# A change to a kernel

A Trainium2 kernel in Tile for eight cores. Each change is traced through the code before it is run; then its result is given, and at the end why.

## The inputs

From the reference program:

~~~python
D_MODEL = 1024
BATCH = 1
SEQ = 1024
DEPTH = 1
CHUNK = 64
Q_BLOCK = 128
A_HEADS = 8
A_HEAD_DIM = D_MODEL // 16
A_WIDTH = A_HEADS * A_HEAD_DIM
POOL_WINDOWS = (2, 4, 8, 16)
POOL_GROUPS = len(POOL_WINDOWS)
POOL_WIDTH = D_MODEL // 4
POOL_GROUP_DIM = POOL_WIDTH // POOL_GROUPS
CONV_WIDTH = D_MODEL // 4
CONV_K = 3
N_BRANCH = 3
MIX_WIDTH = A_WIDTH + POOL_WIDTH + CONV_WIDTH
D_FF = 4 * D_MODEL
RMS_EPS = 1e-6
NEG_INF = -1e30
IN_COLS = 3 * A_WIDTH + A_HEADS + POOL_WIDTH + 3 * CONV_WIDTH + N_BRANCH * D_MODEL
kernel_name = 'hybrid_fox_pool_conv_block'
_drawn_inputs = setup_float32
def setup_float32(seed: int = 0) -> dict:
    key = jax.random.key(0)
    ks = jax.random.split(key, 20)
    def nrm(k, shape, std):
        return jax.random.normal(k, shape, jnp.float32) * std
    d = D_MODEL
    branch_row_scale = jnp.concatenate([
        jnp.full((A_WIDTH,), A_WIDTH ** -0.5, jnp.float32),
        jnp.full((POOL_WIDTH,), POOL_WIDTH ** -0.5, jnp.float32),
        jnp.full((CONV_WIDTH,), CONV_WIDTH ** -0.5, jnp.float32)])
    return {
        'x': nrm(ks[0], (BATCH, SEQ, d), 1.0),
        'c': nrm(ks[1], (BATCH, d), 1.0),
        'w_ada': nrm(ks[2], (DEPTH, d, 6 * d), 0.5 * d ** -0.5),
        'b_ada': nrm(ks[3], (DEPTH, 6 * d), 0.02),
        'g_mix_pre': 1.0 + nrm(ks[4], (DEPTH, d), 0.05),
        'g_mix_post': 1.0 + nrm(ks[5], (DEPTH, d), 0.05),
        'g_ff_pre': 1.0 + nrm(ks[6], (DEPTH, d), 0.05),
        'g_ff_post': 1.0 + nrm(ks[7], (DEPTH, d), 0.05),
        'w_in': nrm(ks[8], (DEPTH, d, IN_COLS), d ** -0.5),
        'b_f': 3.0 + nrm(ks[9], (DEPTH, A_HEADS), 0.1),
        'w_pool': nrm(ks[10], (DEPTH, POOL_GROUPS, POOL_GROUP_DIM, POOL_GROUP_DIM), POOL_GROUP_DIM ** -0.5),
        'pool_scale': 1.0 + nrm(ks[11], (DEPTH, POOL_WIDTH), 0.1),
        'conv_w': nrm(ks[12], (DEPTH, CONV_K, CONV_WIDTH), CONV_K ** -0.5),
        'w_branch': nrm(ks[13], (DEPTH, MIX_WIDTH, d), 1.0) * branch_row_scale[None, :, None],
        'w_out': nrm(ks[14], (DEPTH, d, d), d ** -0.5),
        'w_ff1': nrm(ks[15], (DEPTH, d, D_FF), d ** -0.5),
        'w_ff2': nrm(ks[16], (DEPTH, D_FF, d), D_FF ** -0.5),
    }
def setup_float32(seed=0):
    import zlib
    import numpy as np
    out = dict(_drawn_inputs(seed))
    spreads = {}
    factors = {'g_mix_post': 3.491,
     'g_ff_pre': 3.494,
     'g_ff_post': 4.117,
     'b_f': 64.0,
     'pool_scale': 3.445}
    for name, (base, spread) in spreads.items():
        noise = np.random.default_rng([zlib.crc32(name.encode()), seed]).standard_normal(out[name].shape)
        drawn = base * np.exp(spread * noise) if base else spread * noise
        out[name] = __import__('jax').numpy.asarray(drawn.astype(out[name].dtype))
    for name, factor in factors.items():
        out[name] = (out[name] * factor).astype(out[name].dtype)
    return out
def setup_inputs():
    return {k: jnp.asarray(v).astype(jnp.bfloat16) for k, v in setup_float32(0).items()}
~~~

## The kernel

This version passes the check below.

~~~python
import contextlib
import ml_dtypes
import numpy as np
import concourse.bass as bass
from concourse import mybir
from concourse.replica_groups import get_cc_xor_peer_info
BF = mybir.dt.bfloat16
F32 = mybir.dt.float32
ALU = mybir.AluOpType
ACT = mybir.ActivationFunctionType
ENG = mybir.EngineType
EPS = 1e-6
NEG = -1e30
NAT = 193
def input_shard_spec():
    cores = ("core_a", "core_b", "hbm")
    return {
        "c": (None, cores),
        "w_ada": (None, cores, None),
        "w_ff1": (None, None, "hbm"),
        "w_ff2": (None, "hbm", None),
    }
def _consts():
    bf = ml_dtypes.bfloat16
    i = np.arange(128)
    ident = np.eye(128, dtype=np.float32)
    mask_qk = np.where(i[None, :] > i[:, None], NEG, 0.0)
    mask_kq = mask_qk.T.copy()
    def shift(k):
        return (i[:, None] == i[None, :] - k).astype(np.float32), (i[:, None] == i[None, :] - k + 128).astype(np.float32)
    s1, s1x = shift(1)
    s2, s2x = shift(2)
    cb = np.concatenate([ident, mask_qk, mask_kq, s1, s2, s1x, s2x], axis=1).astype(bf)
    band = np.zeros((8, 128, 4, 128), np.float32)
    for h in range(8):
        w = (2, 4, 8, 16)[h // 2]
        d = i[None, :] - i[:, None]
        main = ((d >= 0) & (d < w)).astype(np.float32)
        cross = ((d + 128 >= 0) & (d + 128 < w)).astype(np.float32)
        band[h, :, 0] = main / w - ident
        band[h, :, 1] = cross / w
        first = main / np.minimum(i[None, :] + 1, w) - ident
        hi = first.astype(bf).astype(np.float32)
        band[h, :, 2] = hi
        band[h, :, 3] = first - hi
    cf = np.concatenate([np.triu(np.ones((128, 128), np.float32)), np.ones((128, 128), np.float32)], axis=1)
    return cb, cf, band.reshape(8, 128, 512).astype(bf)
def kernel(tc, ins, outs):
    nc = tc.nc
    G8 = [list(range(8))]
    cb_np, cf_np, band_np = _consts()
    d_cb = nc.inline_tensor(cb_np, name="c_cb")
    d_cf = nc.inline_tensor(cf_np, name="c_cf")
    d_band = nc.inline_tensor(band_np, name="c_band")
    x_d = ins["x"][0]
    w_in = ins["w_in"][0]
    w_in_v = w_in.rearrange("(t p) c -> p t c", p=128)
    w_ada = ins["w_ada"][0]
    wbr_v = ins["w_branch"][0].rearrange("(t p) c -> p t c", p=128)
    wout_v = ins["w_out"][0].rearrange("(t p) c -> p t c", p=128)
    wf1_v = ins["w_ff1"][0].rearrange("(t p) c -> p t c", p=128)
    wf2_v = ins["w_ff2"][0].rearrange("(t p) c -> p t c", p=128)
    out_d = outs[0][0]
    pe, dve, act, gp = nc.tensor, nc.vector, nc.scalar, nc.gpsimd
    with contextlib.ExitStack() as es:
        es.enter_context(nc.allow_non_contiguous_dma(reason="small parameter loads"))
        es.enter_context(nc.allow_low_precision(reason="bf16 matmul operands"))
        sb = es.enter_context(tc.sbuf_pool(name="sb", bufs=1))
        ps = es.enter_context(tc.psum_pool(name="ps", bufs=1))
        def pa(shape, dt=F32, nm="pa"):
            return ps.tile(shape, dt, name=nm, tag="a", bufs=3)
        def pq1(shape, dt=F32, nm="pq1"):
            return ps.tile(shape, dt, name=nm, tag="q", bufs=1)
        def pb(nm="pb"):
            return ps.tile([128, 1024], F32, name=nm, tag="b", bufs=2)
        free = []
        def exchange(out, in_, **kw):
            r = free.pop(0)
            inc = bc.remote_dma_broadcast_einops(out, in_, remote_sem=r, **kw)
            bc.wait_inc(r, inc, acquire=[out])
        def peer_of(arm, xor):
            p = get_cc_xor_peer_info(arm.logical, xor)
            return dict(pid=p.peer_pid, routing_id=p.peer_routing_id, dma_engine_mask=p.peer_dma_mask)
        def swap(cc, sem, out, in_):
            for arm in tc.SwitchCoreId([ENG.Pool], n=128):
                cc.remote_dma(out, in_, remote_sem=sem, **peer_of(arm, 1))
            cc.wait_inc(sem, 16, acquire=[out])
        ld = nc.sync.dma_start
        es.enter_context(tc.manual_schedule(engines={ENG.PE, ENG.Activation, ENG.DVE, ENG.Pool, ENG.SP}))
        apid = act.partition_id()
        xown = sb.tile([128, 1024], BF, name="xown")
        act.dma_start(out=xown[:], in_=x_d[bass.ds(apid * 128, 128), :])
        act.preload_act_table_set("natural_log_exp_and_others")
        ccol = sb.tile([128, 1], BF, name="ccol")
        ld(out=ccol[:], in_=ins["c"][0].rearrange("(p o) -> p o", o=1))
        wa1 = sb.tile([128, 2048], BF, name="wa1", tag="wa1")
        wa2 = sb.tile([128, 4096], BF, name="wa2", tag="wa2")
        ld(out=wa1[:, 0:1024], in_=w_ada[:, 0:1024])
        ld(out=wa1[:, 1024:2048], in_=w_ada[:, 1024:2048])
        xt = sb.tile([128, 8, 1024], BF, name="xt", tag="B")
        xv = x_d.rearrange("(t p) c -> p t c", p=128)
        ld(out=xt[:, 0], in_=xv[:, 0])
        ld(out=xt[:, 1], in_=xv[:, 1])
        cb = sb.tile([128, 7, 128], BF, name="cb")
        ld(out=cb[:, 0], in_=d_cb[:, 0:128])
        ident, mask_qk, mask_kq = cb[:, 0], cb[:, 1], cb[:, 2]
        vrow = sb.tile([80, 128], BF, name="vrow")
        gp.dma_start(out=vrow[0:48], in_=ins["b_ada"][0].rearrange("(j c) -> j c", c=128))
        for n, nm in enumerate(("g_mix_pre", "g_mix_post", "g_ff_pre", "g_ff_post")):
            gp.dma_start(out=vrow[48 + 8 * n : 56 + 8 * n], in_=ins[nm][0].rearrange("(t c) -> t c", c=128))
        ld(out=xt[:, 2], in_=xv[:, 2])
        ld(out=xt[:, 3], in_=xv[:, 3])
        pid = nc.sync.partition_id()
        hold = sb.tile([1, 2, 64], F32, name="hold")
        m1 = sb.tile([128, 16], F32, name="m1")
        m1m = sb.tile([128, 17], F32, name="m1m")
        ev1 = sb.tile([128, 8, 17], F32, name="ev1")
        ev2 = sb.tile([128, 8, 32], F32, name="ev2")
        pcr = sb.tile([128, 2, 8, 32], BF, name="pcr")
        grcv = sb.tile([128, 8, 3, 128], BF, name="grcv")
        rcv = sb.tile([128, 8, 64], BF, name="rcv")
        bc_block = tc.collective(replica_groups=G8, shared_outs=[ev1[:], ev2[:], pcr[:], grcv[:], rcv[:]], sems=6)
        bc = bc_block.__enter__()
        free += list(bc.sems)
        ones = sb.tile([128, 128], BF, name="ones")
        dve.memset(ones[:], 1.0)
        epsc = sb.tile([128, 2], F32, name="epsc")
        dve.memset(epsc[:, 0:1], EPS)
        dve.memset(epsc[:, 1:2], 4.0 * EPS)
        eps1, eps4 = epsc[:, 0:1], epsc[:, 1:2]
        wz = sb.tile([128, 512], BF, name="wz")
        dve.memset(wz[:], 0.0)
        def warm(n):
            p = pa([128, 512], F32, "warm")
            for _ in range(n):
                pe.matmul(p[:], lhsT=ones[:], rhs=wz[:], start=True, stop=True)
        def rsqrt(out, in_, bias):
            act.activation(out, in_, ACT.Ln, scale=1.0 / 1024, bias=bias)
            act.activation(out, out, ACT.Exp, scale=-0.5)
        th = sb.tile([128, 1], F32, name="th")
        act.activation(th[:], ccol[:], ACT.Exp, scale=-1.0)
        sc = sb.tile([128, 1], BF, name="sc")
        dve.tensor_scalar(th[:], th[:], 1.0, None, ALU.add)
        dve.reciprocal(th[:], th[:])
        dve.tensor_tensor(sc[:], th[:], ccol[:], ALU.mult)
        def mod_part(w, n, mine, every):
            p = pq1([128, n], F32, "pmod")
            for j in range(n):
                pe.matmul(p[:, j : j + 1], lhsT=w[:, j * 128 : j * 128 + 128], rhs=sc[:], start=True, stop=True)
            dve.tensor_copy(mine[:, 0:n], p[:])
            exchange(every[:], mine[:], repeat="R p f -> S p R f")
        warm(6)
        sqo = sb.tile([128, 1024], BF, name="sqo", tag="sq")
        act.activation(sqo[:], xown[:], ACT.Square, accum_out=m1m[:, 16:17])
        mod_part(wa1, 16, m1m, ev1)
        ld(out=hold[:, 0, 0:16], in_=m1m[0:1, 0:16])
        wn = sb.tile([128, 8, NAT], BF, name="wn")
        wqk = sb.tile([128, 8, 128], BF, name="wqk", tag="wqk")
        ld(out=wn[:, :, 0:64], in_=w_in_v[:, :, bass.ds(pid * 64 + 1024, 64)])
        ld(out=wn[:, :, 64:65], in_=w_in_v[:, :, bass.ds(pid + 1536, 1)])
        for n in range(4):
            ld(out=wn[:, :, 65 + 32 * n : 97 + 32 * n], in_=w_in_v[:, :, bass.ds(pid * 32 + 1544 + 256 * n, 32)])
        ld(out=xt[:, 4], in_=xv[:, 4])
        ld(out=wqk[:, :, 0:64], in_=w_in_v[:, :, bass.ds(pid * 64, 64)])
        ld(out=wqk[:, :, 64:128], in_=w_in_v[:, :, bass.ds(pid * 64 + 512, 64)])
        for i in range(5, 8):
            ld(out=xt[:, i], in_=xv[:, i])
        bfb = sb.tile([128, 1], BF, name="bfb")
        ld(out=bfb[:], in_=ins["b_f"][:, bass.ds(pid, 1)].broadcast_to([128, 1]))
        cwr = sb.tile([128, 3, 32], BF, name="cwr")
        ld(out=cwr[:], in_=ins["conv_w"][:, :, bass.ds(pid * 32, 32)].broadcast_to([128, 3, 32]))
        wg = sb.tile([128, 3, 8, 128], BF, name="wg", tag="wg")
        ld(out=wg[:, 1], in_=w_in_v[:, :, bass.ds(pid * 128 + 2568 + 1024, 128)])
        cf = sb.tile([128, 256], F32, name="cf")
        ld(out=cf[:], in_=d_cf[:, :])
        ld(out=cb[:, 1:7].rearrange("p a b -> p (a b)"), in_=d_cb[:, 128:896])
        ld(out=wg[:, 2], in_=w_in_v[:, :, bass.ds(pid * 128 + 2568 + 2048, 128)])
        band = sb.tile([128, 4, 128], BF, name="band")
        ld(out=band[:].rearrange("p a b -> p (a b)"), in_=d_band[bass.ds(pid, 1), :, :].rearrange("o p c -> p (o c)"))
        ld(out=wg[:, 0], in_=w_in_v[:, :, bass.ds(pid * 128 + 2568, 128)])
        wpl = sb.tile([128, 2, 128], BF, name="wpl")
        dve.memset(wpl[:], 0.0)
        for g in range(4):
            q = (g % 2) * 64
            ld(out=wpl[q : q + 64, g // 2, q : q + 64], in_=ins["w_pool"][0, g])
        psc = sb.tile([128, 2], BF, name="psc")
        ld(out=psc[:], in_=ins["pool_scale"][0].rearrange("(b p) -> p b", p=128))
        for i in range(4):
            ld(out=wa2[:, i * 1024 : i * 1024 + 1024], in_=w_ada[:, 2048 + i * 1024 : 3072 + i * 1024])
        wbr = sb.tile([128, 8, 1024], BF, name="wbr", tag="wbr")
        for t in (4, 5, 6, 7, 0, 1, 2, 3):
            ld(out=wbr[:, t], in_=wbr_v[:, t])
        wout = sb.tile([128, 8, 1024], BF, name="wout")
        for t in range(8):
            ld(out=wout[:, t], in_=wout_v[:, t])
        vT = sb.tile([128, 80], F32, name="vT")
        warm(5)
        pv = pq1([128, 80], BF, "pv")
        pe.transpose(pv[:], vrow[:], ident[0:80, 0:80])
        warm(4)
        QT = sb.tile([128, 1024], BF, name="QT", tag="qt")
        KT = sb.tile([128, 1024], BF, name="KT", tag="kt")
        V = sb.tile([128, 8, 65], BF, name="V")
        gp.memset(QT[64:128], 0.0)
        gp.memset(KT[64:128], 0.0)
        gp.memset(QT[64:67], 1.0)
        gp.memset(KT[96:98], 1.0)
        gp.memset(V[:, :, 64:65], 1.0)
        hT = sb.tile([128, 8, 1024], BF, name="hT", tag="D")
        ss = sb.tile([128, 8], F32, name="ss")
        dg = sb.tile([128, 8, 128], BF, name="dg")
        def diag(i, n):
            dve.tensor_tensor(dg[:, i : i + n], ident.unsqueeze(1).broadcast_to([128, n, 128]), ss[:, i : i + n].unsqueeze(2).broadcast_to([128, n, 128]), ALU.mult)
        def normT(out, i, t):
            pe.matmul(out, lhsT=xt[:, i, t * 128 : t * 128 + 128], rhs=dg[:, i], start=True, stop=True)
        def modulate(t, hf, p, eng):
            dst = hT[:, t, hf * 512 : hf * 512 + 512]
            if eng is act:
                act.activation(dst, p, ACT.Identity, scale=A1[:, t : t + 1], bias=B1[:, t : t + 1])
            else:
                dve.tensor_scalar(dst, p, A1[:, t : t + 1], B1[:, t : t + 1], ALU.mult, ALU.add)
        dve.tensor_copy(vT[:], pv[:])
        rsqrt(ss[:], ev1[:, :, 16], eps1)
        A1 = sb.tile([128, 8], F32, name="A1")
        B1 = m1[:, 0:8]
        dve.tensor_reduce(m1[:], ev1[:, :, 0:16].rearrange("p r j -> p j r"), mybir.AxisListType.X, ALU.add)
        diag(0, 4)
        dve.tensor_tensor(m1[:], m1[:], vT[:, 0:16], ALU.add)
        dve.scalar_tensor_tensor(A1[:], m1[:, 8:16], 1.0, vT[:, 48:56], ALU.add, ALU.mult)
        diag(4, 4)
        bb = [pb("pt0"), pb("pt1")]
        pbank = [bb[0][:, 0:512], bb[0][:, 512:1024], bb[1][:, 0:512], bb[1][:, 512:1024]]
        pbank += [pa([128, 512], F32, "pt")[:] for _ in range(3)] + [pq1([128, 512], F32, "pt")[:]]
        ORDER0 = (0, 2, 1, 3, 4, 5, 6, 7)
        for t in ORDER0:
            for i in range(4):
                normT(pbank[t][:, i * 128 : i * 128 + 128], i, t)
        for t in ORDER0:
            modulate(t, 0, pbank[t], act if t in (2, 3, 5, 7) else dve)
        fn = sb.tile([128, 8], F32, name="fn")
        up = sb.tile([128, 8, 32], BF, name="up")
        cu = sb.tile([128, 8, 32], F32, name="cu")
        cgb = sb.tile([128, 8, 32], F32, name="cgb")
        def z_nat(hf, order, ahead=None):
            pn = [pb(f"pn{b}")[:].rearrange("p (i c) -> p i c", i=2) for b in range(2)]
            for t in order:
                if ahead:
                    ahead(t)
                for b in range(2):
                    for i in range(2):
                        row = hf * 512 + (b * 2 + i) * 128
                        pe.matmul(pn[b][:, i, 0:NAT], lhsT=hT[:, t, row : row + 128], rhs=wn[:, t], start=t == 0, stop=t == 7)
            return pn
        def z_qk(hf):
            cols = slice(hf * 512, hf * 512 + 512)
            pq = pq1([128, 512], F32, "pqk")
            for t in range(8):
                pe.matmul(pq[:], lhsT=wqk[:, t], rhs=hT[:, t, cols], start=t == 0, stop=t == 7)
            return pq
        def qk_evac(hf, pq):
            cols = slice(hf * 512, hf * 512 + 512)
            act.mul(QT[0:64, cols], pq[0:64], 0.125)
            dve.tensor_copy(KT[0:64, cols], pq[64:128])
        def z_f(hf, pn):
            for b in range(2):
                i2 = slice(hf * 4 + b * 2, hf * 4 + b * 2 + 2)
                dve.tensor_scalar(fn[:, i2].unsqueeze(2), pn[b][:, :, 64:65], bfb[:], None, ALU.add)
        def z_evac(hf, pn):
            def on_act(b):
                i2 = slice(hf * 4 + b * 2, hf * 4 + b * 2 + 2)
                act.copy(V[:, i2, 0:64], pn[b][:, :, 0:64])
                act.copy(cgb[:, i2], pn[b][:, :, 129:161])
            def on_dve(b):
                i2 = slice(hf * 4 + b * 2, hf * 4 + b * 2 + 2)
                dve.tensor_copy(up[:, i2], pn[b][:, :, 65:97])
                dve.tensor_copy(cu[:, i2], pn[b][:, :, 97:129])
                dve.tensor_tensor(cu[:, i2], cu[:, i2], pn[b][:, :, 161:193], ALU.mult)
            on_act(0)
            on_dve(1)
            on_act(1)
            on_dve(0)
        pn = z_nat(0, ORDER0)
        def normT1(t):
            if t > 7:
                return
            p = pa([128, 512], F32, "pt")
            for i in range(4, 8):
                normT(p[:, (i - 4) * 128 : (i - 3) * 128], i, t)
            modulate(t, 1, p[:], act if t % 2 else dve)
        z_f(0, pn)
        z_evac(0, pn)
        pqk = z_qk(0)
        normT1(0)
        normT1(1)
        normT1(2)
        qk_evac(0, pqk)
        wf1 = [sb.tile([128, 8, 1024], BF, name=f"wf1_{n}", tag="BH"[n]) for n in range(2)]
        def load_f1(n):
            for t in range(8):
                ld(out=wf1[n][:, t], in_=wf1_v[:, t, n * 1024 : n * 1024 + 1024])
        load_f1(0)
        load_f1(1)
        pn = z_nat(1, range(8), lambda t: normT1(t + 3))
        fa = sb.tile([128, 8], F32, name="fa")
        sp = sb.tile([128, 16], F32, name="sp")
        dve.memset(sp[:, 8:9], 0.0)
        z_f(1, pn)
        act.activation(fa[:], fn[:], ACT.Abs)
        act.activation(fa[:], fa[:], ACT.Exp, scale=-1.0)
        act.activation(fa[:], fa[:], ACT.Ln, bias=1.0)
        dve.tensor_scalar(fn[:], fn[:], 0.0, None, ALU.min)
        dve.tensor_tensor(sp[:, 0:8], fa[:], fn[:], ALU.subtract)
        dve.tensor_tensor_scan(sp[:, 9:16], sp[:, 8:9].broadcast_to([128, 7]), sp[:, 0:7], 0.0, ALU.add, ALU.add)
        z_evac(1, pn)
        pqk = z_qk(1)
        gsnd = sb.tile([128, 3, 1024], BF, name="gsnd", tag="s6")
        def gate(n, hf, p, ts=range(8)):
            for t in ts:
                pe.matmul(p, lhsT=wg[:, n, t], rhs=hT[:, t, hf * 512 : hf * 512 + 512], start=t == 0, stop=t == 7)
            if ts[-1] == 7:
                act.activation(gsnd[:, n, hf * 512 : hf * 512 + 512], p, ACT.Tanh, scale=0.5)
        pcum = pa([128, 8], F32, "pcum")
        pe.matmul(pcum[:], lhsT=cf[:, 0:128], rhs=sp[:, 0:8], start=True, stop=False)
        pe.matmul(pcum[:], lhsT=cf[:, 128:256], rhs=sp[:, 8:16], start=False, stop=True)
        cum = sb.tile([128, 8], F32, name="cum")
        c3 = sb.tile([128, 8, 3], BF, name="c3")
        dve.tensor_copy(c3[:, :, 0], pcum[:])
        dve.tensor_tensor(cum[:], pcum[:], c3[:, :, 0], ALU.subtract)
        dve.tensor_copy(c3[:, :, 1], cum[:])
        dve.tensor_tensor(cum[:], cum[:], c3[:, :, 1], ALU.subtract)
        dve.tensor_copy(c3[:, :, 2], cum[:])
        qk_evac(1, pqk)
        gate(1, 0, pa([128, 512], F32, "pg")[:])
        for hf in range(2):
            prow = pa([128, 512], F32, "prow")
            for i in range(4):
                pe.matmul(prow[64:67, i * 128 : (i + 1) * 128], lhsT=c3[:, hf * 4 + i], rhs=ident, start=True, stop=True)
            if hf:
                act.copy(KT[64:67, 512:1024], prow[64:67])
            else:
                dve.tensor_copy(KT[64:67, 0:512], prow[64:67])
        m2m = sb.tile([128, 32], F32, name="m2m")
        mod_part(wa2, 32, m2m, ev2)
        gate(1, 1, pa([128, 512], F32, "pg")[:])
        cuk = sb.tile([128, 3, 8, 32], BF, name="cuk")
        for k in range(3):
            dve.tensor_tensor(cuk[:, k], cu[:], cwr[:, 2 - k : 3 - k].broadcast_to([128, 8, 32]), ALU.mult)
        pcs = sb.tile([128, 8, 2, 32], BF, name="pcs")
        pp = pq1([128, 2, 8, 32], F32, "pp")
        pe.matmul(pp[:, 0, 1:8], lhsT=band[:, 0], rhs=up[:, 1:8], start=True, stop=False)
        pe.matmul(pp[:, 0, 1:8], lhsT=band[:, 1], rhs=up[:, 0:7], start=False, stop=True)
        pe.matmul(pp[:, 0, 0], lhsT=band[:, 2], rhs=up[:, 0], start=True, stop=False)
        pe.matmul(pp[:, 0, 0], lhsT=band[:, 3], rhs=up[:, 0], start=False, stop=True)
        pe.matmul(pp[:, 1], lhsT=ident, rhs=cuk[:, 0], start=True, stop=False)
        for k in (1, 2):
            pe.matmul(pp[:, 1, 1:8], lhsT=cb[:, 4 + k], rhs=cuk[:, k, 0:7], start=False, stop=False)
        for k in (1, 2):
            pe.matmul(pp[:, 1], lhsT=cb[:, 2 + k], rhs=cuk[:, k], start=False, stop=k == 2)
        negm = sb.tile([128, 8], F32, name="negm")
        nm2 = sb.tile([128, 8, 2], BF, name="nm2")
        def s_max(i):
            n = (i + 1) * 128
            p = pa([128, 512], F32, "pS") if i < 4 else pb("pS")
            q = slice(i * 128, i * 128 + 128)
            for c0 in range(0, n, 512):
                c1 = min(n, c0 + 512)
                pe.matmul(p[:, c0:c1], lhsT=QT[0:67, q], rhs=KT[0:67, c0:c1], start=True, stop=c1 != n)
            pe.matmul(p[:, q], lhsT=ident, rhs=mask_qk, start=False, stop=True)
            dve.tensor_reduce(negm[:, i : i + 1], p[:, 0:n], mybir.AxisListType.X, ALU.max, negate=True)
        def m_split(hf):
            sl = slice(hf * 4, hf * 4 + 4)
            dve.tensor_copy(nm2[:, sl, 0], negm[:, sl])
            dve.tensor_tensor(nm2[:, sl, 1], negm[:, sl], nm2[:, sl, 0], ALU.subtract)
        def m_rows(hf):
            p = pa([128, 512], F32, "pm")
            for i in range(4):
                pe.matmul(p[96:98, i * 128 : (i + 1) * 128], lhsT=nm2[:, hf * 4 + i], rhs=ident, start=True, stop=True)
            act.copy(QT[96:98, hf * 512 : hf * 512 + 512], p[96:98])
        PT = sb.tile([128, 8, 1024], BF, name="PT", tag="E")
        snd = sb.tile([128, 8, 64], BF, name="snd")
        def s_exp(hf, js):
            for j in js:
                k = slice(j * 128, j * 128 + 128)
                c0 = max(j * 128, hf * 512)
                c1 = hf * 512 + 512
                p = pa([128, 512], F32, "pST")
                o = c0 - hf * 512
                diag = c0 == j * 128
                pe.matmul(p[:, o:512], lhsT=KT[0:98, k], rhs=QT[0:98, c0:c1], start=True, stop=not diag)
                if diag:
                    pe.matmul(p[:, o : o + 128], lhsT=ident, rhs=mask_kq, start=False, stop=True)
                act.activation(PT[:, j, c0:c1], p[:, o:512], ACT.Exp)
        def p_v(hf):
            po = pq1([128, 4, 65], F32, "po")
            for i in range(4):
                q = slice((hf * 4 + i) * 128, (hf * 4 + i) * 128 + 128)
                for j in range(hf * 4 + i + 1):
                    pe.matmul(po[:, i], lhsT=PT[:, j, q], rhs=V[:, j], start=j == 0, stop=j == hf * 4 + i)
            rs = sb.tile([128, 4, 1], F32, name="rs", bufs=2)
            dve.reciprocal(rs[:], po[:, :, 64:65])
            dve.tensor_tensor(snd[:, hf * 4 : hf * 4 + 4], po[:, :, 0:64], rs[:].broadcast_to([128, 4, 64]), ALU.mult)
        for i in range(4):
            s_max(i)
        m_split(0)
        act.copy(pcs[:, :, 0], pp[:, 0])
        dve.tensor_tensor(pcs[:, :, 1], pp[:, 1], cgb[:], ALU.mult)
        exchange(pcr[:], pcs[:], rearrange="R p S b f -> S p b R f")
        s_max(4)
        s_max(5)
        m_rows(0)
        gate(2, 0, pa([128, 512], F32, "pg")[:])
        s_max(6)
        s_max(7)
        m_split(1)
        s_exp(0, range(0, 4))
        p_v(0)
        m_rows(1)
        m2 = sb.tile([128, 32], F32, name="m2")
        dve.tensor_reduce(m2[:], ev2[:].rearrange("p r j -> p j r"), mybir.AxisListType.X, ALU.add)
        dve.tensor_tensor(m2[:], m2[:], vT[:, 16:48], ALU.add)
        A2 = sb.tile([128, 8], F32, name="A2")
        B2 = m2[:, 8:16]
        dve.scalar_tensor_tensor(A2[:], m2[:, 16:24], 1.0, vT[:, 64:72], ALU.add, ALU.mult)
        m2f = sb.tile([128, 2, 8], BF, name="m2f")
        dve.tensor_tensor(m2f[:, 0], m2[:, 0:8], vT[:, 56:64], ALU.mult)
        dve.tensor_tensor(m2f[:, 1], m2[:, 24:32], vT[:, 72:80], ALU.mult)
        pscf = sb.tile([128, 2], F32, name="pscf")
        dve.tensor_copy(pscf[:], psc[:])
        wpT = sb.tile([128, 2, 128], BF, name="wpT")
        pw = pa([128, 2, 128], BF, "pwp")
        for b_ in range(2):
            pe.transpose(pw[:, b_], wpl[:, b_], ident)
        for b_ in range(2):
            dve.tensor_scalar(wpT[:, b_], pw[:, b_], pscf[:, b_ : b_ + 1], None, ALU.mult)
        gate(2, 1, pa([128, 512], F32, "pg")[:])
        exchange(grcv[:, :, 1:3], gsnd[:, 1:3].rearrange("p b (s f) -> p b s f", s=8), rearrange="R p b S f -> S p R b f")
        wb2 = sb.tile([128, 2, 1024], BF, name="wb2")
        def fold(b_):
            p = pb("pwb")
            for hf in range(2):
                pe.matmul(p[:, hf * 512 : hf * 512 + 512], lhsT=wpT[:, b_], rhs=wbr[:, 4 + b_, hf * 512 : hf * 512 + 512], start=True, stop=True)
            dve.tensor_copy(wb2[:, b_], p[:])
        pm2 = pq1([16, 128], BF, "pm2")
        pe.transpose(pm2[:], m2f[:].rearrange("p n t -> p (n t)"), ident)
        m2r = sb.tile([16, 128], BF, name="m2r")
        dve.tensor_copy(m2r[:], pm2[:])
        m2row = sb.tile([1, 2, 1024], BF, name="m2row")
        ld(out=m2row[:].rearrange("o n (t c) -> o (n t) c", c=128), in_=m2r[:])
        s_exp(1, range(0, 2))
        fold(0)
        pg = pb("pg")[:, 0:512]
        for j, ts in ((2, range(0, 3)), (3, range(3, 6)), (4, range(6, 8))):
            s_exp(1, (j,))
            gate(0, 0, pg, ts)
        fold(1)
        s_exp(1, (5,))
        brT = sb.tile([128, 8, 128], BF, name="brT")
        pT = pq1([128, 4, 128], BF, "pbT")
        for t in range(2):
            pe.transpose(pT[:, t], pcr[:, 0, 4 * t : 4 * t + 4].rearrange("p r f -> p (r f)"), ident)
            pe.transpose(pT[:, 2 + t], pcr[:, 1, 4 * t : 4 * t + 4].rearrange("p r f -> p (r f)"), ident)
        dve.tensor_copy(brT[:, 4:8], pT[:])
        gall = sb.tile([128, 2, 1024], BF, name="gall")
        def replicate(n, hf, eng):
            p = pa([128, 512], F32, "pgall")
            pe.matmul(p[:], lhsT=ones[0:1], rhs=m2row[0:1, n, hf * 512 : hf * 512 + 512], start=True, stop=True)
            dst = gall[:, n, hf * 512 : hf * 512 + 512]
            if eng is act:
                act.copy(dst, p[:])
            else:
                dve.tensor_copy(dst, p[:])
        s_exp(1, (6, 7))
        p_v(1)
        exchange(rcv[:], snd[:], rearrange="R p S f -> S p R f")
        gate(0, 1, pa([128, 512], F32, "pg")[:])
        exchange(grcv[:, :, 0:1], gsnd[:, 0:1].rearrange("p b (s f) -> p b s f", s=8), rearrange="R p b S f -> S p R b f")
        act.preload_act_table_set("sqrt_and_friends")
        prod = sb.tile([128, 8, 2, 128], BF, name="prod", tag="wa1")
        mg = sb.tile([128, 8, 128], BF, name="mg", tag="wqk")
        m12 = sb.tile([128, 8, 128], BF, name="m12")
        for f in range(0, 8, 4):
            p = pb("pbr")
            p4 = p[:].rearrange("p (f b r) -> p f b r", f=4, b=2)
            for df in range(4):
                fs = slice((f + df) * 128, (f + df) * 128 + 128)
                for t in range(2):
                    pe.matmul(p4[:, df, 0], lhsT=wb2[:, t, fs], rhs=brT[:, 4 + t], start=t == 0, stop=t == 1)
                for t in range(2):
                    pe.matmul(p4[:, df, 1], lhsT=wbr[:, 6 + t, fs], rhs=brT[:, 6 + t], start=t == 0, stop=t == 1)
            dve.scalar_tensor_tensor(prod[:, f : f + 4], grcv[:, f : f + 4, 1:3], 1.0, p4, ALU.add, ALU.mult)
            gp.tensor_tensor(m12[:, f : f + 4], prod[:, f : f + 4, 0], prod[:, f : f + 4, 1], ALU.add)
        bc_block.__exit__(None, None, None)
        wf2 = [sb.tile([128, 8, 1024], BF, name=f"wf2_{n}", tag="DE"[n]) for n in range(2)]
        gate_ld = sb.tile([1, 64], BF, name="gate_ld")
        ld(out=gate_ld[:], in_=rcv[0:1, 0])
        for n in range(2):
            for t in range(8):
                ld(out=wf2[n][:, t], in_=wf2_v[:, n * 8 + t])
        pT = pa([128, 4, 128], BF, "paT")
        for t in range(4):
            pe.transpose(pT[:, t], rcv[:, 2 * t : 2 * t + 2].rearrange("p r f -> p (r f)"), ident)
        act.copy(brT[:, 0:4], pT[:])
        for hf in range(2):
            replicate(0, hf, act)
        pr0 = sb.tile([128, 8, 128], BF, name="pr0")
        py = [(pq1 if k == 3 else pa)([128, 512], F32, f"py{k}") for k in range(4)]
        for f in range(0, 8, 4):
            p = pb("pba")[:, 0:512].rearrange("p (f r) -> p f r", f=4)
            for df in range(4):
                fs = slice((f + df) * 128, (f + df) * 128 + 128)
                for t in range(4):
                    pe.matmul(p[:, df], lhsT=wbr[:, t, fs], rhs=brT[:, t], start=t == 0, stop=t == 3)
            dve.scalar_tensor_tensor(pr0[:, f : f + 4], grcv[:, f : f + 4, 0], 1.0, p, ALU.add, ALU.mult)
            dve.tensor_tensor(mg[:, f : f + 4], pr0[:, f : f + 4], m12[:, f : f + 4], ALU.add)
        sx0 = sb.tile([128, 1], F32, name="sx0")
        junk0 = sb.tile([128, 1024], BF, name="sq", tag="sq")
        act.activation(junk0[:], xown[:], ACT.Square, scale=1.0 / 32, accum_out=sx0[:])
        dve.tensor_scalar(sx0[:], sx0[:], EPS, None, ALU.add)
        ychunks = ((0, 256), (256, 576), (576, 896), (896, 1024))
        for f0, f1, ks in ((0, 4, (0, 1)), (4, 8, (0, 1)), (0, 8, (2,)), (0, 8, (3,))):
            for k in ks:
                c0, c1 = ychunks[k]
                for f in range(f0, f1):
                    pe.matmul(py[k][:, 0 : c1 - c0], lhsT=mg[:, f], rhs=wout[:, f, c0:c1], start=f == 0, stop=f == 7)
        def half(ap, hf):
            return ap[:, hf * 512 : hf * 512 + 512]
        warm(10)
        yg = sb.tile([128, 1024], BF, name="yg")
        sy = sb.tile([128, 3, 5], F32, name="sy")
        dve.memset(sy[:, :, 4:5], 0.0)
        dve.memset(sy[:, 0, 4:5], 4.0 * EPS)
        for k, (c0, c1) in enumerate(ychunks):
            p = py[k][:, 0 : c1 - c0]
            dve.tensor_tensor(yg[:, c0:c1], p, gall[:, 0, c0:c1], ALU.mult)
            j1 = sb.tile([128, 512], BF, name="j1", tag="sq")
            act.activation(j1[:, 0 : c1 - c0], p, ACT.Square, scale=1.0 / 32, accum_out=sy[:, 0, k : k + 1])
            j2 = sb.tile([128, 512], BF, name="j2", tag="sq2")
            dve.scalar_tensor_tensor(j2[:, 0 : c1 - c0], yg[:, c0:c1], 2.0 / 1024, xown[:, c0:c1], ALU.mult, ALU.mult, accum_out=sy[:, 2, k : k + 1])
            j3 = sb.tile([128, 512], BF, name="j3", tag="sq")
            act.activation(j3[:, 0 : c1 - c0], yg[:, c0:c1], ACT.Square, scale=1.0 / 32, accum_out=sy[:, 1, k : k + 1])
        sv = sb.tile([128, 8], F32, name="sv")
        ia, rs_, u, r2 = (sv[:, i : i + 1] for i in range(3, 7))
        dve.tensor_reduce(sv[:, 0:3], sy[:], mybir.AxisListType.X, ALU.add)
        dve.reciprocal(ia, sv[:, 0:1])
        act.activation(rs_, ia, ACT.Sqrt)
        dve.tensor_scalar(u, sv[:, 1:2], ia, sx0[:], ALU.mult, ALU.add)
        dve.scalar_tensor_tensor(u, sv[:, 2:3], rs_, u, ALU.mult, ALU.add)
        dve.reciprocal(u, u)
        act.activation(r2, u, ACT.Sqrt)
        dg2 = sb.tile([128, 2, 128], BF, name="dg2")
        dve.tensor_scalar(dg2[:, 0], ident, r2, None, ALU.mult)
        dve.tensor_scalar(dg2[:, 1], ident, r2, rs_, ALU.mult, ALU.mult)
        h2T = sb.tile([128, 2, 8, 128], BF, name="h2T")
        yrcv = sb.tile([128, 1024], BF, name="yrcv")
        fall = sb.tile([128, 2, 8, 512], BF, name="fall", tag="wbr")
        p2p = es.enter_context(tc.collective(replica_groups=G8, shared_outs=[h2T[:, 1], yrcv[:], fall[:]], sems=6))
        for t in range(8):
            fs = slice(t * 128, t * 128 + 128)
            p = (pb("ph") if t in (3, 4) else pq1([128, 128], F32, "ph") if t == 5 else pa([128, 128], F32, "ph"))[:, 0:128]
            pe.matmul(p, lhsT=xown[:, fs], rhs=dg2[:, 0], start=True, stop=False)
            pe.matmul(p, lhsT=yg[:, fs], rhs=dg2[:, 1], start=False, stop=True)
            if t % 2:
                act.activation(h2T[:, 0, t], p, ACT.Identity, scale=A2[:, t : t + 1], bias=B2[:, t : t + 1])
            else:
                dve.tensor_scalar(h2T[:, 0, t], p, A2[:, t : t + 1], B2[:, t : t + 1], ALU.mult, ALU.add)
        swap(p2p, p2p.sems[0], h2T[:, 1], h2T[:, 0])
        x1 = sb.tile([128, 1024], F32, name="x1", tag="wa1")
        dve.scalar_tensor_tensor(x1[:], yg[:], rs_, xown[:], ALU.mult, ALU.add)
        hid = sb.tile([128, 2, 16, 128], BF, name="hid", tag="wa2")
        for rw in range(2):
            for c4 in range(4):
                p = pa([128, 4, 128], F32, "pf1")
                for c in range(4):
                    ch = (c4 * 4 + c) * 128
                    for t in range(8):
                        pe.matmul(p[:, c], lhsT=wf1[ch // 1024][:, t, ch % 1024 : ch % 1024 + 128], rhs=h2T[:, rw, t], start=t == 0, stop=t == 7)
                rl = sb.tile([128, 4, 128], BF, name="rl", bufs=2)
                act.activation(rl[:], p[:], ACT.Relu)
                dve.tensor_tensor(hid[:, rw, c4 * 4 : c4 * 4 + 4], rl[:], rl[:], ALU.mult)
                if rw == 0 and c4 < 2:
                    replicate(1, c4, act)
        def ff2(p, rw, hf):
            for c in range(16):
                pe.matmul(p, lhsT=hid[:, rw, c], rhs=wf2[c // 8][:, c % 8, hf * 512 : hf * 512 + 512], start=c == 0, stop=c == 15)
        ysnd = sb.tile([128, 1024], BF, name="ysnd")
        for hf in range(2):
            p = pa([128, 512], F32, "py2")
            ff2(p[:], 1, hf)
            if hf:
                dve.tensor_copy(half(ysnd, hf), p[:])
            else:
                act.copy(half(ysnd, hf), p[:])
        swap(p2p, p2p.sems[1], yrcv[:], ysnd[:])
        s2 = sb.tile([128, 4], F32, name="s2")
        tmp = sb.tile([128, 1024], BF, name="tmp")
        zchunks = ((0, 512), (512, 768), (768, 1024))
        p2 = [pa([128, 512], F32, f"pz{k}") for k in range(3)]
        for k, (c0, c1) in enumerate(zchunks):
            p = p2[k][:, 0 : c1 - c0]
            for c in range(16):
                pe.matmul(p, lhsT=hid[:, 0, c], rhs=wf2[c // 8][:, c % 8, c0:c1], start=c == 0, stop=False)
            pe.matmul(p, lhsT=ident, rhs=yrcv[:, c0:c1], start=False, stop=True)
            j1 = sb.tile([128, 512], BF, name="j1", tag="sq")
            act.activation(j1[:, 0 : c1 - c0], p, ACT.Square, scale=1.0 / 32, accum_out=s2[:, k : k + 1])
            if k == 1:
                dve.tensor_scalar(s2[:, 3:4], s2[:, 0:1], s2[:, 1:2], EPS, ALU.add, ALU.add)
            dve.tensor_tensor(tmp[:, c0:c1], p, gall[:, 1, c0:c1], ALU.mult)
        rs2 = s2[:, 2:3]
        dve.tensor_tensor(rs2, rs2, s2[:, 3:4], ALU.add)
        dve.reciprocal(rs2, rs2)
        act.activation(rs2, rs2, ACT.Sqrt)
        fin = sb.tile([128, 2, 512], BF, name="fin")
        out_v = out_d.rearrange("(r p) c -> p r c", p=128)
        for hf in range(2):
            dve.scalar_tensor_tensor(fin[:, hf], half(tmp, hf), rs2, half(x1, hf), ALU.mult, ALU.add)
        for arm in tc.SwitchCoreId([ENG.Pool, ENG.SP], n=128):
            rank = arm.logical % 8
            if rank == 0:
                ld(out=out_v[:, 0], in_=fin[:].rearrange("p a b -> p (a b)"))
                for hf in range(2):
                    for die in range(2):
                        rows = slice(1, 4) if die == 0 else slice(4, 8)
                        p2p.wait_inc(p2p.sems[2 + die * 2 + hf], (3 * 16, 4 * 8)[die], acquire=[fall[:, hf, rows]])
                        ld(out=out_v[:, rows, hf * 512 : hf * 512 + 512], in_=fall[:, hf, rows])
            else:
                for hf in range(2):
                    p2p.remote_dma(fall[:, hf, rank], fin[:, hf], remote_sem=p2p.sems[2 + rank // 4 * 2 + hf], **peer_of(arm, rank))
~~~

## The check

Each version is built for the chip and then run in the instruction-level simulator with its race detector on. The run must end, and the outputs must be finite and agree with the reference within bounds. A version can fail by a data race, a semaphore race, a deadlock, NaN or inf, wrong values, a read of memory that it has not written, or a refusal by the build. The simulator fills memory that was never written with NaN and refuses most reads of bytes that still belong to an earlier tile. Tile gives a tile its slot at its first write; tiles of one tag take their slots in the order in which the code first writes them, while other ready work may be reordered; a deadlock over slots is found when the kernel is built.

## Change 1, to the kernel above

~~~diff
--- before.py
+++ after.py
@@ -51,6 +51,7 @@
     cb_np, cf_np, band_np = _consts()
     d_cb = nc.inline_tensor(cb_np, name="c_cb")
     d_cf = nc.inline_tensor(cf_np, name="c_cf")
+    d_sel = nc.inline_tensor(np.eye(8, dtype=np.float32), name="c_sel")
     d_band = nc.inline_tensor(band_np, name="c_band")
     x_d = ins["x"][0]
     w_in = ins["w_in"][0]
@@ -97,7 +98,7 @@
         wa2 = sb.tile([128, 4096], BF, name="wa2", tag="wa2")
         ld(out=wa1[:, 0:1024], in_=w_ada[:, 0:1024])
         ld(out=wa1[:, 1024:2048], in_=w_ada[:, 1024:2048])
-        xt = sb.tile([128, 8, 1024], BF, name="xt", tag="B")
+        xt = sb.tile([128, 4, 1024], BF, name="xt", tag="B")
         xv = x_d.rearrange("(t p) c -> p t c", p=128)
         ld(out=xt[:, 0], in_=xv[:, 0])
         ld(out=xt[:, 1], in_=xv[:, 1])
@@ -109,17 +110,22 @@
         for n, nm in enumerate(("g_mix_pre", "g_mix_post", "g_ff_pre", "g_ff_post")):
             gp.dma_start(out=vrow[48 + 8 * n : 56 + 8 * n], in_=ins[nm][0].rearrange("(t c) -> t c", c=128))
         ld(out=xt[:, 2], in_=xv[:, 2])
-        ld(out=xt[:, 3], in_=xv[:, 3])
         pid = nc.sync.partition_id()
+        xcol = sb.tile([128, 4, 128], BF, name="xcol")
+        ld(out=xcol[:], in_=xv[:, 4:8, bass.ds(pid * 128, 128)])
+        sel = sb.tile([128, 8], F32, name="sel")
+        hsn_ld = sb.tile([1, 64], BF, name="hsn_ld")
+        hsn = sb.tile([128, 512], BF, name="hsn")
         hold = sb.tile([1, 2, 64], F32, name="hold")
         m1 = sb.tile([128, 16], F32, name="m1")
-        m1m = sb.tile([128, 17], F32, name="m1m")
-        ev1 = sb.tile([128, 8, 17], F32, name="ev1")
+        m1m = sb.tile([128, 18], F32, name="m1m")
+        ev1 = sb.tile([128, 8, 18], F32, name="ev1")
         ev2 = sb.tile([128, 8, 32], F32, name="ev2")
         pcr = sb.tile([128, 2, 8, 32], BF, name="pcr")
         grcv = sb.tile([128, 8, 3, 128], BF, name="grcv")
         rcv = sb.tile([128, 8, 64], BF, name="rcv")
-        bc_block = tc.collective(replica_groups=G8, shared_outs=[ev1[:], ev2[:], pcr[:], grcv[:], rcv[:]], sems=6)
+        hT = sb.tile([128, 8, 1024], BF, name="hT", tag="D")
+        bc_block = tc.collective(replica_groups=G8, shared_outs=[ev1[:], hT[:], ev2[:], pcr[:], grcv[:], rcv[:]], sems=7)
         bc = bc_block.__enter__()
         free += list(bc.sems)
         ones = sb.tile([128, 128], BF, name="ones")
@@ -150,21 +156,23 @@
             dve.tensor_copy(mine[:, 0:n], p[:])
             exchange(every[:], mine[:], repeat="R p f -> S p R f")
         warm(6)
+        sqo2 = sb.tile([128, 448], BF, name="sqo2", tag="sq2")
         sqo = sb.tile([128, 1024], BF, name="sqo", tag="sq")
-        act.activation(sqo[:], xown[:], ACT.Square, accum_out=m1m[:, 16:17])
+        act.activation(sqo[:, 0:576], xown[:, 0:576], ACT.Square, accum_out=m1m[:, 16:17])
+        dve.scalar_tensor_tensor(sqo2[:], xown[:, 576:1024], 1.0, xown[:, 576:1024], ALU.mult, ALU.mult, accum_out=m1m[:, 17:18])
         mod_part(wa1, 16, m1m, ev1)
         ld(out=hold[:, 0, 0:16], in_=m1m[0:1, 0:16])
+        ld(out=xt[:, 3], in_=xv[:, 3])
+        ld(out=sel[:], in_=d_sel[bass.ds(pid, 1), :].broadcast_to([128, 8]))
         wn = sb.tile([128, 8, NAT], BF, name="wn")
         wqk = sb.tile([128, 8, 128], BF, name="wqk", tag="wqk")
         ld(out=wn[:, :, 0:64], in_=w_in_v[:, :, bass.ds(pid * 64 + 1024, 64)])
         ld(out=wn[:, :, 64:65], in_=w_in_v[:, :, bass.ds(pid + 1536, 1)])
         for n in range(4):
             ld(out=wn[:, :, 65 + 32 * n : 97 + 32 * n], in_=w_in_v[:, :, bass.ds(pid * 32 + 1544 + 256 * n, 32)])
-        ld(out=xt[:, 4], in_=xv[:, 4])
         ld(out=wqk[:, :, 0:64], in_=w_in_v[:, :, bass.ds(pid * 64, 64)])
         ld(out=wqk[:, :, 64:128], in_=w_in_v[:, :, bass.ds(pid * 64 + 512, 64)])
-        for i in range(5, 8):
-            ld(out=xt[:, i], in_=xv[:, i])
+        ld(out=hsn_ld[:], in_=hsn[0:1, 0:64])
         bfb = sb.tile([128, 1], BF, name="bfb")
         ld(out=bfb[:], in_=ins["b_f"][:, bass.ds(pid, 1)].broadcast_to([128, 1]))
         cwr = sb.tile([128, 3, 32], BF, name="cwr")
@@ -206,7 +214,6 @@
         gp.memset(QT[64:67], 1.0)
         gp.memset(KT[96:98], 1.0)
         gp.memset(V[:, :, 64:65], 1.0)
-        hT = sb.tile([128, 8, 1024], BF, name="hT", tag="D")
         ss = sb.tile([128, 8], F32, name="ss")
         dg = sb.tile([128, 8, 128], BF, name="dg")
         def diag(i, n):
@@ -220,32 +227,51 @@
             else:
                 dve.tensor_scalar(dst, p, A1[:, t : t + 1], B1[:, t : t + 1], ALU.mult, ALU.add)
         dve.tensor_copy(vT[:], pv[:])
-        rsqrt(ss[:], ev1[:, :, 16], eps1)
+        dve.tensor_tensor(ss[:], ev1[:, :, 16], ev1[:, :, 17], ALU.add)
+        rsqrt(ss[:], ss[:], eps1)
         A1 = sb.tile([128, 8], F32, name="A1")
         B1 = m1[:, 0:8]
         dve.tensor_reduce(m1[:], ev1[:, :, 0:16].rearrange("p r j -> p j r"), mybir.AxisListType.X, ALU.add)
-        diag(0, 4)
+        for i in range(4):
+            if i % 2:
+                act.mul(dg[:, i], ident, ss[:, i : i + 1])
+            else:
+                dve.tensor_scalar(dg[:, i], ident, ss[:, i : i + 1], None, ALU.mult)
         dve.tensor_tensor(m1[:], m1[:], vT[:, 0:16], ALU.add)
         dve.scalar_tensor_tensor(A1[:], m1[:, 8:16], 1.0, vT[:, 48:56], ALU.add, ALU.mult)
         diag(4, 4)
+        AB = sb.tile([128, 2], F32, name="AB")
+        junks = sb.tile([128, 2, 8], F32, name="junks")
+        dve.scalar_tensor_tensor(junks[:, 0], A1[:], 1.0, sel[:], ALU.mult, ALU.mult, accum_out=AB[:, 0:1])
+        dve.scalar_tensor_tensor(junks[:, 1], B1, 1.0, sel[:], ALU.mult, ALU.mult, accum_out=AB[:, 1:2])
         bb = [pb("pt0"), pb("pt1")]
         pbank = [bb[0][:, 0:512], bb[0][:, 512:1024], bb[1][:, 0:512], bb[1][:, 512:1024]]
-        pbank += [pa([128, 512], F32, "pt")[:] for _ in range(3)] + [pq1([128, 512], F32, "pt")[:]]
+        pbank += [pa([128, 512], F32, "pt")[:] for _ in range(3)]
         ORDER0 = (0, 2, 1, 3, 4, 5, 6, 7)
-        for t in ORDER0:
+        def norm_tile(t):
             for i in range(4):
                 normT(pbank[t][:, i * 128 : i * 128 + 128], i, t)
+        for t in ORDER0[:4]:
+            norm_tile(t)
+        pown = pq1([128, 512], F32, "pown")
+        for i in range(4):
+            pe.matmul(pown[:, i * 128 : i * 128 + 128], lhsT=xcol[:, i], rhs=dg[:, 4 + i], start=True, stop=True)
+        for t in ORDER0[4:7]:
+            norm_tile(t)
+        pbank.append(pa([128, 512], F32, "pt")[:])
+        norm_tile(7)
         for t in ORDER0:
             modulate(t, 0, pbank[t], act if t in (2, 3, 5, 7) else dve)
+            if t == 2:
+                act.activation(hsn[:], pown[:], ACT.Identity, scale=AB[:, 0:1], bias=AB[:, 1:2])
+                exchange(hT[:, :, 512:1024], hsn[:], repeat="R p f -> S p R f")
         fn = sb.tile([128, 8], F32, name="fn")
         up = sb.tile([128, 8, 32], BF, name="up")
         cu = sb.tile([128, 8, 32], F32, name="cu")
         cgb = sb.tile([128, 8, 32], F32, name="cgb")
-        def z_nat(hf, order, ahead=None):
+        def z_nat(hf, order):
             pn = [pb(f"pn{b}")[:].rearrange("p (i c) -> p i c", i=2) for b in range(2)]
             for t in order:
-                if ahead:
-                    ahead(t)
                 for b in range(2):
                     for i in range(2):
                         row = hf * 512 + (b * 2 + i) * 128
@@ -280,19 +306,9 @@
             on_act(1)
             on_dve(0)
         pn = z_nat(0, ORDER0)
-        def normT1(t):
-            if t > 7:
-                return
-            p = pa([128, 512], F32, "pt")
-            for i in range(4, 8):
-                normT(p[:, (i - 4) * 128 : (i - 3) * 128], i, t)
-            modulate(t, 1, p[:], act if t % 2 else dve)
         z_f(0, pn)
         z_evac(0, pn)
         pqk = z_qk(0)
-        normT1(0)
-        normT1(1)
-        normT1(2)
         qk_evac(0, pqk)
         wf1 = [sb.tile([128, 8, 1024], BF, name=f"wf1_{n}", tag="BH"[n]) for n in range(2)]
         def load_f1(n):
@@ -300,7 +316,7 @@
                 ld(out=wf1[n][:, t], in_=wf1_v[:, t, n * 1024 : n * 1024 + 1024])
         load_f1(0)
         load_f1(1)
-        pn = z_nat(1, range(8), lambda t: normT1(t + 3))
+        pn = z_nat(1, range(8))
         fa = sb.tile([128, 8], F32, name="fa")
         sp = sb.tile([128, 16], F32, name="sp")
         dve.memset(sp[:, 8:9], 0.0)
~~~

### Trace

1. Hunks in the diff's order.
 - `d_sel`: an 8×8 F32 identity in DRAM.
 - `xt` shrinks from 8 to 4 row tiles, tag "B".
 - The `xt[:, 3]` load moves later. `xcol`, `sel`, `hsn_ld` and `hsn` are declared, and `xcol` is loaded. `m1m` and `ev1` widen to 18. `hT` (tag "D") moves up and joins `shared_outs`; `sems` goes from 6 to 7.
 - The square sum splits into ACT columns 0:576 and DVE columns 576:1024, the latter through `sqo2`, tag "sq2".
 - The SP queue gets the late `xt[:, 3]`, `sel`, and `ld(out=hsn_ld[:], in_=hsn[0:1, 0:64])`; the loads of `xt[:, 4..7]` go.
 - The old `hT` declaration goes.
 - `ss` is now a sum of two columns. `dg[:, 0..3]` is built one tile at a time on ACT and DVE. `AB`, `junks`, `pown`, a fourth "a" tile and an exchange of `hsn` into `hT[:, :, 512:1024]` are added.
 - `normT1` and the `ahead` hook go.

2. `xt` and its readers. `normT` reads `xt[:, i]` for i in 0..3 only, now that `normT1` (i in 4..7) is gone. Tiles 0, 1, 2 are loaded before the collective and tile 3 after `hold`, all ahead of `norm_tile`. Tag "B" keeps its size from `wf1_0`, 8·1024·2 = 16384 bytes. No reader of `xt[:, 4:8]` is left.

3. Does the new half compute the right thing? `xcol[:, i]` holds tokens (4+i)·128.. by features pid·128... The matmul `lhsT=xcol[:, i], rhs=dg[:, 4 + i]` gives [feature, token] scaled by `ss[:, 4+i]`. `sel` on core r is row r of the identity, so `AB[:, 0]` sums A1·e_r = A1[:, r], and `AB[:, 1]` = B1[:, r]. `hsn` is therefore feature tile r for tokens 512..1023. The exchange pattern puts source R at `hT[:, R, 512:1024]`, whose shape [128, 8, 512] fits an [128, 512] source repeated over R. For core 0, a middle core 3 and core 7 the target tiles are 0, 3 and 7. Values agree with what `normT1` made.

4. `sel` is loaded by `d_sel[bass.ds(pid, 1), :].broadcast_to([128, 8])`, before the DVE reads it in the trace. `pid` is taken on SP one line above `xcol`. Both are ordered.

5. Semaphores. `exchange` pops one each time: ev1, hT, ev2, pcr, grcv 1:3, rcv, grcv 0:1. That is 7 pops against `sems=7`. Each has its own `wait_inc`, so no wait shares a semaphore. Closed.

6. Square sum. `m1m[:, 16:17]` and `m1m[:, 17:18]` are written by ACT and DVE before `mod_part` sends all 18 columns. `dve.tensor_copy(mine[:, 0:n], p[:])` fills 0:16. `ev1[:, :, 16]` plus `ev1[:, :, 17]` is the full sum for 1024 columns (576 + 448). The two DVE inputs start in one quadrant. `sqo2` shares "sq2" with `j2`, written much later.

7. Per-tile diagonals. `act.mul(dg[:, i], ident, ss[:, i : i + 1])` uses a [128, 1] F32 pointer scale, legal per the Trainium skill's ScalarE page. `diag(4, 4)` covers 4..7. Each of the eight tiles is written before use.

8. PSUM slots. Tag "a" has 3 slots: `pbank[4..6]` take them, and `pbank[7]` is a fourth "a" tile first written by `norm_tile(7)`, ahead in the code of `modulate(4, 0, pbank[4])`. Does PE wait for ever? DVE runs modulates 0, 1, 4, 6 and ACT runs 2, `hsn`, 3, 5, 7. DVE's modulate 4 needs `norm_tile(4)`, which PE issued before `norm_tile(7)`, and modulates 0 and 1 need only earlier banks. So the slot frees and PE goes on; no cycle. `pown` takes the one "q" bank after `pv`, whose reader `dve.tensor_copy(vT[:], pv[:])` stands earlier. The next "q" tile, `pqk`, follows the read of `pown`.

9. `hT` across cores. Peers write columns 512:1024, local modulates write 0:512; disjoint. `z_nat(1)` and `z_qk(1)` read the right half after `wait_inc(r, inc, acquire=[out])`. `wf2_0`, the next "D" tile, is loaded after `bc_block.__exit__`. Closed.

10. Space. New per partition: `xcol` 1024, `hsn` 1024, `hsn_ld` 128, and `sel`, `AB`, `junks` and wider `ev1` about 170 more, near 2.3 KiB. A rough sum of all tags comes to about 203,000 of about 212,800 bytes, so more than 5 KiB stays free.

11. `hsn`: who writes it before its first read? In code order, after `hsn = sb.tile([128, 512], BF, name="hsn")` the first access is
 `ld(out=hsn_ld[:], in_=hsn[0:1, 0:64])`
 right after the `wqk` loads. The only writer is
 `act.activation(hsn[:], pown[:], ACT.Identity, scale=AB[:, 0:1], bias=AB[:, 1:2])`
 in the modulate loop at t == 2, far below. Could an earlier call write it? `mod_part(wa1, 16, m1m, ev1)` touches `m1m` and `ev1`; `warm` touches `ones` and `wz`; no memset names `hsn`. It is not in `shared_outs` either.

12. Could the load be held until the later write? Dependencies come from the accesses already traced. At the load there is no earlier write of `hsn`, so no read-after-write edge exists; the later activation is only a write after that read. The tile gets its slot at its first write, so at this load it has no slot at all. The comparable `ld(out=hold[:, 0, 0:16], in_=m1m[0:1, 0:16])` differs: `m1m` is written above it. The line looks meant to pace the SP queue behind the activation, but its place gives the opposite order. That `hsn_ld` is never consumed does not help, because the source read itself is of unwritten bytes.

13. Weighing. Steps 2 to 10 close. Step 11 is certain on every schedule and is met at the load, before any numeric result: 64 elements of a tile with no write behind them. The forecast is a read of never-written memory; a plain build refusal is a lesser alternative, depending on where the missing write is noticed.

Verdict before the run: it reads memory that it has not written, or goes out of bounds (chance of passing: 6 in 100).

### Result

The version read memory that it had not written, or went out of bounds.

~~~text
concourse.bass_interp.WorkerFailure: Worker process crashed during simulation: 1 (exit code 1), 2 (exit code 1), 4 (exit code 1), 5 (exit code 1), 6 (exit code 1), 7 (exit code 1), 8 (exit code 1)
Worker 1 raised RuntimeError: Attempt to read data for sbuf tensor hsn_131 (id: 16) accessed memory that's uninitialized
(The other workers' errors are in this exception's `raised`, and on stderr.)
~~~

## Trying a fix

Step 11 found this fault: the message's `hsn_131` on worker 1 is the tile `hsn`, read by the `hsn_ld` load with no write before it. The repair must place that read below the activation, its only writer. The similar loads through `hold` and `gate_ld` already follow their writers.

~~~diff
--- before.py
+++ after.py
@@ -173,5 +173,4 @@
         ld(out=wqk[:, :, 0:64], in_=w_in_v[:, :, bass.ds(pid * 64, 64)])
         ld(out=wqk[:, :, 64:128], in_=w_in_v[:, :, bass.ds(pid * 64 + 512, 64)])
-        ld(out=hsn_ld[:], in_=hsn[0:1, 0:64])
         bfb = sb.tile([128, 1], BF, name="bfb")
         ld(out=bfb[:], in_=ins["b_f"][:, bass.ds(pid, 1)].broadcast_to([128, 1]))
@@ -266,4 +265,5 @@
                 act.activation(hsn[:], pown[:], ACT.Identity, scale=AB[:, 0:1], bias=AB[:, 1:2])
                 exchange(hT[:, :, 512:1024], hsn[:], repeat="R p f -> S p R f")
+                ld(out=hsn_ld[:], in_=hsn[0:1, 0:64])
         fn = sb.tile([128, 8], F32, name="fn")
         up = sb.tile([128, 8, 32], BF, name="up")
~~~

The load now follows the activation in the code, so it waits for bytes that exist, and it holds the later SP loads, `load_f1` first. The activation waits only on `pown` and `AB`, whose inputs were loaded earlier, so no cycle appears. Tile counts and space stay as built. The loads from `bfb` to `wout` are no longer behind it. The remaining risk is a second fault in the shared half of `hT`, which the first run never reached; seven pops match seven semaphores. Chance of passing: 88 in 100.

The patched version passed the check.

The pass confirms that the read now waits for its source and that no second fault hid behind the first; the patched version was not run on a chip. It cures the fault. It gives up part of the pacing: the loads from `bfb` to `wout` no longer stand behind `hsn_ld`, and moving them down with it should keep that. "whose inputs were loaded earlier" is false of both: `pown` reads `dg[:, 4 + i]`, which is built from `ss`, and `ss`, `A1` and `B1` all need `ev1`, which the cores exchange. That exchange stands above the moved load and does not need it, so there is still no cycle.

## Why change 1 failed

The deciding rule is the check's: memory that was never written may as a rule not be read, and Tile takes a read's dependencies on its data only from accesses that stand above it in the code. Before the change neither `hsn` nor this load existed, and the pacing load through `hold` stood below the instructions that write `m1m`.

On a chip the stale bytes would reach only `hsn_ld`, which no printed line reads, and the later activation fills `hsn` before the exchange sends it. Outputs would likely be unharmed, and only the intended pacing of the loads would be lost (not run). The checker alone objects.

The trace in hindsight. The forecast was right, and steps 11 and 12 decided it. Step 10's "about 203,000" was given with no addition shown, but adding the printed tiles, one size per tag (two for `rs` and `rl`, which have `bufs=2`) and each rounded up to 32 bytes, gives 203,008, so it holds; that the failing build reached simulation also shows that the tiles fit. The patched version keeps the seven exchanges, the split square sum, `pown` and the fourth "a" tile, so its pass settles for the simulator the doubts of steps 3, 5, 6, 8 and 9. Step 13 left a build refusal open; the message came from a simulation worker, which closes it.

To carry over. When a dummy load is added in Tile to hold a DMA queue behind a compute result, check that the load is written below the instruction that produces its source; above it, the load does not wait for that instruction, and where nothing earlier wrote the source it reads unwritten bytes. The same holds for any other read.
